# A change to a kernel

A Trainium2 kernel in Tile. Each change is traced through the code before it is run; then its result is given, and at the end why.

## The inputs

From the reference program:

~~~python
D_MODEL = 2048
BATCH = 1
SEQ = 256
DEPTH = 2
CHUNK = 64
Q_BLOCK = 128
N_MIXERS = 2
CONV_WIDTH = 31
N_HEADS = 16
QK_NOPE_DIM = 128
QK_ROPE_DIM = 64
V_HEAD_DIM = 128
Q_LORA_RANK = 512
KV_LORA_RANK = 512
D_FF = 4 * D_MODEL
ROPE_THETA = 10000.0
NORM_EPS = 1e-6
LN_EPS = 1e-5
N_CONV_LAYERS = (DEPTH + 1) // 2
N_MLA_LAYERS = DEPTH // 2
kernel_name = "hybrid_conformer_conv_mla_sqrelu_trunk"
_drawn_inputs = setup_inputs
def setup_inputs(seed: int = 0) -> dict:
    key = jax.random.key(seed)
    ks = iter(jax.random.split(key, 32))
    f32 = jnp.float32
    def dense(shape, fan_in):
        return jax.random.normal(next(ks), shape, f32) * (fan_in ** -0.5)
    def gain(shape):
        return 1.0 + 0.02 * jax.random.normal(next(ks), shape, f32)
    def bias(shape):
        return 0.02 * jax.random.normal(next(ks), shape, f32)
    Nc, Nm, D = N_CONV_LAYERS, N_MLA_LAYERS, D_MODEL
    x = jax.random.normal(next(ks), (BATCH, SEQ, D), f32)
    positions = jnp.broadcast_to(jnp.arange(SEQ, dtype=jnp.int32)[None, :], (BATCH, SEQ))
    return {
        "x": x,
        "positions": positions,
        "norm_mixer_g": gain((DEPTH, D)),
        "norm_mlp_g": gain((DEPTH, D)),
        "conv_w_pw1": dense((Nc, D, 2 * D), D),
        "conv_b_pw1": bias((Nc, 2 * D)),
        "conv_w_dw": dense((Nc, CONV_WIDTH, D), CONV_WIDTH),
        "conv_b_dw": bias((Nc, D)),
        "conv_ln_g": gain((Nc, D)),
        "conv_ln_b": bias((Nc, D)),
        "conv_w_pw2": dense((Nc, D, D), D),
        "conv_b_pw2": bias((Nc, D)),
        "mla_w_in": dense((Nm, D, Q_LORA_RANK + KV_LORA_RANK + QK_ROPE_DIM), D),
        "mla_q_norm_g": gain((Nm, Q_LORA_RANK)),
        "mla_kv_norm_g": gain((Nm, KV_LORA_RANK)),
        "mla_w_q_up": dense((Nm, Q_LORA_RANK, N_HEADS * (QK_NOPE_DIM + QK_ROPE_DIM)), Q_LORA_RANK),
        "mla_w_kv_up": dense((Nm, KV_LORA_RANK, N_HEADS * (QK_NOPE_DIM + V_HEAD_DIM)), KV_LORA_RANK),
        "mla_w_o": dense((Nm, N_HEADS * V_HEAD_DIM, D), N_HEADS * V_HEAD_DIM),
        "mlp_w1": dense((DEPTH, D, D_FF), D),
        "mlp_w2": dense((DEPTH, D_FF, D), D_FF),
        "final_norm_g": gain((D,)),
    }
def setup_inputs(seed=0):
    import zlib
    import numpy as np
    out = dict(_drawn_inputs(seed))
    spreads = {}
    factors = {'norm_mixer_g': 4.019,
     'conv_b_pw1': 4.105,
     'conv_ln_g': 3.94,
     'conv_ln_b': 4.626,
     'conv_b_pw2': 2.671,
     'mla_q_norm_g': 8.0,
     'mla_kv_norm_g': 8.0,
     'final_norm_g': 2.905}
    for name, (base, spread) in spreads.items():
        noise = np.random.default_rng([zlib.crc32(name.encode()), seed]).standard_normal(out[name].shape)
        drawn = base * np.exp(spread * noise) if base else spread * noise
        out[name] = __import__('jax').numpy.asarray(drawn.astype(out[name].dtype))
    for name, factor in factors.items():
        out[name] = (out[name] * factor).astype(out[name].dtype)
    return out
~~~

## The kernel

This version passes the check below. Parts that the changes do not touch are left out, as marked.

~~~python
import math
from contextlib import ExitStack
from fractions import Fraction
import concourse.bass as bass
import concourse.tile as tile
from concourse import mybir
from concourse._compat import with_exitstack
from concourse.masks import make_identity
F32 = mybir.dt.float32
F32R = mybir.dt.float32r
BF16 = mybir.dt.bfloat16
I32 = mybir.dt.int32
# ... lines 13 to 15 left out
P = 128
D = 2048
KC = D // P
T = 2
S = T * P
FF = 4 * D
NB = 512
NNB = D // NB
W = 31
PAD = W - 1
H = 16
DN = 128
DR = 64
DV = 128
QR = 512
KR = 512
CHUNK = 64
HALVES = 2
PAD_CONST = 24
PAD_SMALL = 16
PAD_RIGHT = 48
PAD_KV = 8
# ... lines 38 to 48 stand in the diff
N_WARM_GAP = 12
N_WARM_LN = (6, 13, 7, 13)
EPS = 1e-6
LN_EPS = 1e-5
SCALE = (DN + DR) ** -0.5
NEG = -1.0e30
TWO_PI = 2.0 * math.pi
def two_pi_parts(n, bits=6):
    rest = Fraction("6.283185307179586476925286766559005768394338798750")
    parts, lsb = [], Fraction(1, 8)
    for _ in range(n):
        q = (rest // lsb) * lsb
        parts.append(float(q))
        rest -= q
        lsb /= 1 << bits
    return parts
PI_PARTS = two_pi_parts(9)
@with_exitstack
# ... lines 67 to 92 left out
):
    nc = tc.nc
    PSUM = bass.MemoryType.PSUM
    const = ctx.enter_context(tc.tile_pool(name="const", bufs=1))
    main = ctx.enter_context(tc.tile_pool(name="main", bufs=1))
    wpool = ctx.enter_context(tc.tile_pool(name="wpool", bufs=2))
    small = ctx.enter_context(tc.tile_pool(name="small", bufs=2))
    psum, psum_cx = {}, [ExitStack()]
    def repool(name, **banks):
        psum_cx[0].close()
        psum_cx[0] = ExitStack()
        for kind, n in banks.items():
            psum[kind] = psum_cx[0].enter_context(tc.tile_pool(name=kind + name, bufs=n, space=PSUM, reuse_waits="tile"))
# ... lines 106 to 108 left out
    for i, eps in enumerate((EPS, LN_EPS)):
        eps_cols[eps] = pad_const[:, i : i + 1]
        nc.vector.memset(eps_cols[eps], eps)
    small.tile([P, PAD_SMALL], F32, tag="pad_small", name="pad_small", bufs=1)
    edge = ctx.enter_context(tc.tile_pool(name="edge", bufs=1, side="right"))
# ... lines 114 to 116 left out
    def nm(s):
        uid[0] += 1
        return f"{s}_{uid[0]}"
    def acc_tile():
        return psum["acc"].tile([P, NB], F32, tag="acc", name=nm("acc"))
    def tr_tile():
        return psum["tr"].tile([P, NB], F32, tag="tr", name=nm("tr"))
    def load(srcs, nj, parts=1):
        raw = wpool.tile([P, nj, sum(src.shape[-1] for src in srcs)], F32, tag="raw", name=nm("raw"), bufs=3)
        for h in range(parts):
            js = slice(h * nj // parts, (h + 1) * nj // parts)
            at = 0
            for src in srcs:
                nc.sync.dma_start(raw[:, js, at : at + src.shape[-1]], src[:, js, :])
                at += src.shape[-1]
        return raw
    def upper_half(raw, h):
        _, nj, cols = raw.shape
        js = slice(h * nj // 2, (h + 1) * nj // 2)
        hi = wpool.tile([P, nj // 2, cols], F32R, tag="hi", name=nm("hi"), bufs=WB)
        lo = wpool.tile([P, nj // 2, cols], F32R, tag="lo", name=nm("lo"), bufs=WB)
# ... lines 138 to 144 left out
    def split(raw, eng):
        half = raw.shape[1] // 2
        parts = [split_half(raw, h, eng) for h in range(2)]
        def at_j(j):
            hi, lo = parts[j // half]
            return hi[:, j % half, :], lo[:, j % half, :]
# ... lines 151 to 153 left out
    def rows(w, k0, nk, c0, n):
        return w[k0 * P : (k0 + nk) * P, c0 : c0 + n].rearrange(
            "(j p) n -> p j n", p=P
        )
    def mm3(ps, sh, sl, mh, ml, start, stop):
        nc.tensor.matmul(ps, sh, mh, start=start, stop=False)
        nc.tensor.matmul(ps, sl, mh, start=False, stop=False)
        nc.tensor.matmul(ps, sh, ml, start=False, stop=stop)
    def hi_part(ps, hi, scale=1.0):
        nc.scalar.activation(hi, ps, AF.Copy, scale=scale)
    def lo_part(ps, hi, lo, scale=None):
        if scale is None:
            nc.vector.tensor_tensor(lo, ps, hi.bitcast(F32), op=ALU.subtract)
        else:
            nc.vector.scalar_tensor_tensor(
                out=lo, in0=ps, scalar=scale, in1=hi.bitcast(F32), op0=ALU.mult, op1=ALU.subtract
            )
    def rsqrt(ms, n, eps, name, meanwhile=None):
# ... lines 172 to 174 left out
        nc.scalar.activation(t, ms, AF.Sqrt, bias=eps_cols[eps])
        nc.vector.tensor_scalar(v, ms, scalar1=eps, scalar2=None, op0=ALU.add)
        if meanwhile is not None:
# ... lines 178 to 186 left out
    def keep_warm(src, n):
        pt = acc_tile()
        for i in range(n):
            nc.tensor.transpose(pt[:, i % 4 * P : (i % 4 + 1) * P], src, ident)
# ... lines 191 to 198 left out
    def to_T(src, k0, hi, lo, gain):
        pt = tr_tile()
        for j in range(2):
            for t in range(T):
                nc.tensor.transpose(
                    pt[:, j * S + t * P : j * S + (t + 1) * P],
                    src[:, t, (k0 + j) * P : (k0 + j + 1) * P],
                    ident,
                )
        ps = [pt[:, j * S : (j + 1) * S] for j in range(2)]
        for j in range(2):
            hi_part(ps[j], hi(k0 + j), gain[:, k0 + j : k0 + j + 1])
        for j in range(2):
            lo_part(ps[j], hi(k0 + j), lo(k0 + j), gain[:, k0 + j : k0 + j + 1])
    repool("c", acc=4, tr=1, sum=3)
# ... lines 214 to 221 left out
    def stage_rows(pool, srcs, queue):
        stage = pool.tile([P, P], F32, tag="stage", name=nm("stage"), bufs=6)
        at = 0
        for v, r in srcs:
            queue.dma_start(stage[at : at + r, :], v.rearrange("a (c p) -> (a c) p", p=P))
            at += r
        return stage
    def turn(n, stage, pt):
        nc.tensor.transpose(pt[:, :n], stage[:n, :], ident[:n, :n])
    n_vecs, n_vecs2 = (sum(r for _, r in v) for v in (vec_rows, vec_rows2))
    vecs = const.tile([P, n_vecs + n_vecs2], F32, name="vecs")
    at, cols = 0, []
    for _, r in vec_rows + vec_rows2:
        cols.append(vecs[:, at : at + r])
        at += r
    g_mix, g_mlp, b_pw1, b_dw, ln_g, ln_b, g_q, g_kv = cols
# ... lines 238 to 240 left out
    def turn_block(n, gain, raw):
        def turn_squares(a, b):
            src = xs[32 * a : 32 * a + 32, :, n * NB : (n + 1) * NB].rearrange("p t (k b i) -> p b t k i", b=4, i=32)
# ... lines 244 to 249 left out
        return [lambda a=a, b=b: turn_squares(a, b) for a in range(4) for b in range(4)] + [
            lambda j=j: parts(j) for j in range(NB // P)
        ]
    steps = []
    def step(n=1000):
        while steps and n > 0:
            n -= 1
            steps.pop(0)()
    def right_pool(name, bufs):
        xt_cx[0].close()
        xt_cx[0] = ExitStack()
        return xt_cx[0].enter_context(tc.tile_pool(name=name, bufs=bufs, side="right", reuse_waits="tile"))
    ctx.callback(lambda: xt_cx[0].close())
    def open_xt(name):
        pool = right_pool(name, 1)
        xt[:] = [
            pool.tile([P, KC // NNB, 2 * S], F32R, name=nm("xt")) for _ in range(NNB)
# ... lines 267 to 271 left out
    scratch = main.tile([P, NB], F32, name="scratch")
    xh_kt = lambda k, t: xh(k)[:, t * P : (t + 1) * P]
    xl_kt = lambda k, t: xl(k)[:, t * P : (t + 1) * P]
    def residual_stage(last, gain, r_scale=None, raw=None, by_steps=()):
        ssq = small.tile([P, T, NNB + 1], F32, tag="ssq", name=nm("ssq")) if last else None
        def columns(n, half):
            return slice(n * NB + (half or 0) * NB // 2, (n + 1) * NB - (half == 0) * NB // 2)
        def add(n, ps, t, half=None):
            sl = columns(n, half)
            if r_scale is None:
                nc.vector.tensor_tensor(xs[:, t, sl], ps[t], xs[:, t, sl], op=ALU.add)
            else:
                nc.vector.scalar_tensor_tensor(
                    out=xs[:, t, sl], in0=ps[t], scalar=r_scale[:, t : t + 1], in1=xs[:, t, sl],
                    op0=ALU.mult, op1=ALU.add,
                )
        def prepare(n, only=None, half=None):
            sl = columns(n, half)
            if last:
# ... lines 291 to 293 left out
                elif gain is not None:
                    for j in range(2):
                        to_T(xs, 4 * n + 2 * j, xh, xl, gain)
                for t in range(T) if only is None else [only]:
                    i = n + (half or 0)
# ... lines 299 to 302 left out
    def product_A(w, k_lo, nk, hi, lo, add, prepare, blocks=range(NNB), due=(), finish=None, before=None):
        due = list(due)
        for n in blocks:
            ps = [acc_tile() for _ in range(T)]
            n_end = 3 if finish is not None and n == blocks[-1] else 0
            wjs = []
            def products(u, t, to_end=True):
                for j in range(4):
                    k = 4 * u + j
                    mm3(ps[t], hi(k, t), lo(k, t), *wjs[u](j), k == 0, k == nk - 1 - 4 * (not to_end))
            for u in range(nk // 4):
                wjs.append(load_split([rows(w, k_lo + 4 * u, 4, n * NB, NB)], 4))
                if u < nk // 4 - n_end:
                    for j in range(4):
                        k = 4 * u + j
                        for t in range(T):
                            mm3(ps[t], hi(k, t), lo(k, t), *wjs[u](j), k == 0, k == nk - 1)
                while due:
# ... lines 321 to 324 left out
            if n_end:
                for t in range(T):
                    halves = t == T - 1
                    for u in range(nk // 4 - n_end, nk // 4 - halves):
                        products(u, t, not halves)
                    add(n, ps, t)
                    if not halves:
                        prepare(n, t)
                    else:
                        h = NB // 2
                        for c in range(2):
                            o = acc_tile()[:, :h]
# ... lines 337 to 343 left out
            else:
                for t in range(T):
                    add(n, ps, t)
                due.append(n)
        while due:
            prepare(due.pop(0))
    def mlp(layer, ssq, next_gain, finish=None, before=None, beside=None):
        with ExitStack() as cx:
            mp = cx.enter_context(tc.tile_pool(name=f"mp{layer}", bufs=1, reuse_waits="tile"))
# ... lines 353 to 355 left out
            turned = None if next_gain is None else mp.tile([P, NB // P, S], F32, name=nm("turned"))
            for hf in range(HALVES):
                hh, hl = [], []
                for g in range(nkh // 4):
                    ps = [acc_tile() for _ in range(4)]
                    c0 = (hf * nkh + 4 * g) * P
                    for u in range(KC // 4):
                        if u == KC // 4 - 1:
                            step()
                        wj = load_split([rows(mlp_w1[layer], 4 * u, 4, c0, NB)], 4)
                        for j in range(4):
                            k = 4 * u + j
                            wh, wl = wj(j)
                            for b in range(4):
                                bs = slice(b * P, (b + 1) * P)
                                nc.tensor.matmul(ps[b], wh[:, bs], xhl(k), start=k == 0, stop=False)
                                nc.tensor.matmul(ps[b][:, :S], wl[:, bs], xh(k), start=False, stop=k == KC - 1)
                        step(6)
                    if beside is not None and g == 2:
                        beside(mp)
                        beside = None
                    gh = mp.tile([P, 4, S], F32R, tag="gh", name=nm("gh"), bufs=nkh // 4)
                    gl = mp.tile([P, 4, S], F32R, tag="gl", name=nm("gl"), bufs=nkh // 4)
                    for b2 in range(2):
                        v = mp.tile([P, 2, S], F32, tag="v", name=nm("v"), bufs=2)
                        for b in range(2):
                            o = ps[2 * b2 + b]
# ... lines 383 to 388 left out
                    hh.append(gh)
                    hl.append(gl)
# ... lines 391 to 393 left out
                nssq, add, prepare = residual_stage(
                    hf == HALVES - 1, next_gain, r2, turned, () if turned is None else range(NNB - 1)
                )
                product_A(
# ... lines 398 to 404 left out
                    finish=(lambda t: finish(nssq, t)) if finish is not None and hf == HALVES - 1 else None,
# ... lines 406 to 408 left out
    with ExitStack() as cx:
        cv = cx.enter_context(tc.tile_pool(name="cv", bufs=1, reuse_waits="tile"))
        cv2 = cx.enter_context(tc.tile_pool(name="cv2", bufs=2, reuse_waits="tile"))
        NW = W * KC // 4
        w_dw = const.tile([P, W * KC], F32, name="w_dw")
        X_PARTS = [(0, D // 2, 3 * D // 4, D), (0, D // 2, 7 * D // 8, D)]
        X_PARTS = [list(zip(c, c[1:])) for c in X_PARTS]
# ... lines 416 to 430 left out
        def conv_load(n):
# ... lines 432 to 437 left out
            elif n < NU + KC // 2:
                raws[n] = load([rows(conv_w_pw2[0], 2 * (n - NU), 2, 0, 2 * NB)], 2)
        def conv_half(n, h):
            if n < NU + KC // 2:
                wjs[n, h] = split_half(raws[n], h, nc.gpsimd if n <= NU else nc.vector)
        def conv_split(n):
            conv_half(n, 0)
            conv_half(n, 1)
        def conv_w(n, j):
            half = raws[n].shape[1] // 2
            hi, lo = wjs[n, j // half]
            return hi[:, j % half, :], lo[:, j % half, :]
        def conv_mm(c, k0, nk=4, terms=((0, 0), (0, 1), (1, 0))):
            for k in range(k0, k0 + nk):
                w = conv_w(UC * c + k // 8, k % 8)
                for b in range(2):
                    bs = slice(b * P, (b + 1) * P)
                    for i, j in terms:
                        nc.tensor.matmul(
                            pss[c][b][:, :S], w[i][:, bs], (xh, xl)[j](k), start=k == i + j == 0,
                            stop=k == KC - 1 and i == 1,
                        )
# ... lines 460 to 466 stand in the diff
            sg = cv2.tile([P, S], F32, tag="sg", name=nm("sg"), bufs=1)
            va, ga = pss.pop(c)
            nc.scalar.activation(sg, ga[:, :S], AF.Sigmoid, bias=b_pw1[:, KC + c : KC + c + 1])
            if c in (0, KC - 1):
                nc.vector.scalar_tensor_tensor(
                    out=ub[:, PAD:], in0=va[:, :S], scalar=b_pw1[:, c : c + 1], in1=sg, op0=ALU.add, op1=ALU.mult
                )
            else:
                vb = cv2.tile([P, S], F32, tag="vb", name=nm("vb"), bufs=1)
                nc.scalar.activation(vb, va[:, :S], AF.Identity, bias=b_pw1[:, c : c + 1])
                nc.gpsimd.tensor_tensor(ub[:, PAD:], vb, sg, op=ALU.mult)
        def product(c, w, bias=None):
            pr = cv2.tile([P, S], F32, tag="tp", name=nm("tp"), bufs=W - LAST_PE - LAST_DVE + 5)
            if bias is None:
                nc.scalar.activation(pr, ubs[c][:, w : w + S], AF.Copy, scale=tap(c, w))
            else:
                nc.scalar.activation(pr, ubs[c][:, w : w + S], AF.Identity, bias=bias, scale=tap(c, w))
            return pr
        def diag(c, w):
            dg = cv2.tile([P, P], F32, tag="dg", name=nm("dg"), bufs=LAST_PE)
            nc.scalar.activation(dg, ident, AF.Copy, scale=tap(c, w))
            return dg
        dgs, last_sum = [], []
        def last_products(w0, w1):
            for w in range(w0, w1):
                nc.tensor.matmul(
# ... lines 493 to 519 stand in the diff
            )
        def dve_step(c, i):
            if i == 2:
                del left[c]
# ... lines 524 to 556 stand in the diff
                    fill.pop(0)()
                    turns["last"] = None
                    continue
                pick = (free or ready)[0]
                dve_step(*pick)
                turns["last"] = pick
                n += 1
            for f in fill:
                f()
        def to_tokens(c):
            if c % 2 == 0:
                cts[c // 2] = acc_tile() if c == KC - 2 else tr_tile()
            ct = cts[c // 2]
            for t in range(T):
                q = 2 * t + c % 2
                nc.tensor.transpose(
                    ct[:, q * P : (q + 1) * P], ca[:, c, t * P : (t + 1) * P], ident
                )
        def ln_stats(c):
            p, ct = c // 2, cts[c // 2]
            steps = []
            for t in range(T):
                cs = ct[:, t * S : (t + 1) * S]
                if p < KC // 2 - 2:
                    mean, m2 = stats[:, t, p, 1:2], stats[:, t, p, 2:3]
                    nc.scalar.activation(scratch[:, :S], cs, AF.Copy, scale=1.0 / S, accum_out=mean)
                    nc.scalar.activation(scratch[:, :S], cs, AF.Square, bias=mean, scale=-1.0, accum_out=m2)
                else:
                    at = 2 * p - KC // 2 + 2
                    out = stats[:, t, at : at + 2, :].rearrange("p a b -> p (a b)")
                    steps.append(lambda out=out, cs=cs: nc.vector.bn_stats(out, cs))
            return steps
        for n in range(3):
            conv_load(n)
        w_rows = []
        for i in range(4):
            w_rows.append(cv.tile([P, P], F32, tag="stage", name=nm("stage"), bufs=6))
            taps = conv_w_dw[0].rearrange("w (c p) -> (w c) p", p=P)[i * NW : (i + 1) * NW, :]
            nc.sync.dma_start(w_rows[i][:NW, :], taps)
        with tc.manual_schedule():
            warm(AF.Sqrt)
            misc = acc_tile()
            turn(n_vecs, vecs_rows, misc)
            nc.vector.tensor_copy(vecs[:, :n_vecs], misc[:, :n_vecs])
            xst = cv.tile([P, NNB, 6], F32, name="xst")
            xsq = cv.tile([P, 3], F32, name="xsq")
            xmv = cv.tile([P, 2], F32, name="xmv")
            ms0 = cv.tile([P, T], F32, name="ms0")
            for i, (c0, c1) in enumerate(X_PARTS[1]):
                nc.scalar.activation(xn[:, 1, c0:c1], xs[:, 1, c0:c1], AF.Square, accum_out=xsq[:, i : i + 1])
            for n in range(NNB):
                nc.vector.bn_stats(xst[:, n, :], xs[:, 0, n * NB : (n + 1) * NB])
# ... lines 609 to 625 stand in the diff
            for t in range(T):
                turn0(range(8, 12), t)
            busy(N_WARM[2])
            nc.vector.tensor_tensor(xsq[:, 0:1], xsq[:, 0:1], xsq[:, 1:2], op=ALU.add)
            nc.vector.bn_aggr(xmv, xst.rearrange("p a b -> p (a b)"))
            nc.vector.scalar_tensor_tensor(
                out=ms0[:, 0:1], in0=xmv[:, 0:1], scalar=xmv[:, 0:1], in1=xmv[:, 1:2], op0=ALU.mult, op1=ALU.add
            )
            nc.vector.tensor_scalar(
                ms0[:, 1:2], xsq[:, 2:3], scalar1=xsq[:, 0:1], scalar2=1.0 / D, op0=ALU.add, op1=ALU.mult
            )
            r0 = rsqrt(ms0, T, EPS, "n")
            for t in range(T):
                nc.tensor.transpose(
                    misc[:, t * P : (t + 1) * P], r0[:, t : t + 1].broadcast_to([P, P]), ident
                )
            r_row = xn[:, 0, 0:S]
            nc.vector.tensor_copy(r_row, misc[:, :S])
            conv_half(0, 0)
            pss[0] = [acc_tile() for _ in range(2)]
            for i in range(N_WARM[3]):
                nc.tensor.transpose(pss[0][1][:, :P], ident, ident)
            def scaled(*ks):
                for k in ks:
                    nc.vector.scalar_tensor_tensor(
                        out=where[k], in0=where[k], scalar=g_mix[0][:, k : k + 1], in1=r_row,
                        op0=ALU.mult, op1=ALU.mult,
                    )
# ... lines 654 to 669 stand in the diff
            upper(g[0])
            lower(g[0])
            upper(g[1])
            scaled(2)
            lower(g[1])
            scaled(3)
            conv_mm(0, 0, 2, upper_x)
# ... lines 677 to 702 stand in the diff
            for c in range(1, KC + 1):
                n = UC * c
                conv_load(n + 3)
                if c == 4:
# ... lines 707 to 717 stand in the diff
                    uppers = [upper_half(raws[NU + 1], h) for h in range(2)]
                    c = KC - 1
                    nc.vector.tensor_tensor(half(c), pcs[c][0], sides[c][0], op=ALU.add)
                    nc.vector.tensor_tensor(ca[:, c, :], last_sum[0], halves[c], op=ALU.add)
                    conv_load(n + 4)
                    break
                pss[c] = [acc_tile() for _ in range(2)]
                if c > 1:
                    conv_half(n + 1, 0)
# ... lines 727 to 748 stand in the diff
            to_tokens(KC - 2)
            to_tokens(KC - 1)
            for f in ln_stats(KC - 1):
                f()
            keep_warm(ident, N_WARM_LN[1])
            mv = small.tile([P, T, 2], F32, tag="mv", name=nm("mv"))
            for t in range(T):
                nc.vector.bn_aggr(mv[:, t, :], stats[:, t, :, :].rearrange("p a b -> p (a b)"))
            repool("m", acc=6, tr=2)
            mean, scale = (tr_tile()[:, :S] for _ in range(2))
            def spread(dst, src):
                for t in range(T):
                    nc.tensor.transpose(dst[:, t * P : (t + 1) * P], src(t).broadcast_to([P, P]), ident)
            spread(mean, lambda t: mv[:, t, 0:1])
            def ln_op(k, n, row, op):
                o = ca[:, k : k + n, :]
                row = row.rearrange("p (a n) -> p a n", a=1).broadcast_to([P, n, S])
                nc.vector.tensor_tensor(o, o, row, op=op)
# ... lines 767 to 769 left out
            spread(scale, lambda t: rl[:, t : t + 1])
            ps2 = [[acc_tile() for _ in range(T)] for _ in range(2)]
            def ln_norm(k, n=2):
                ln_op(k, n, mean, ALU.subtract)
                ln_op(k, n, scale, ALU.mult)
            def ln_swish(k, n=2):
                for j in range(k, k + n):
                    nc.scalar.activation(
                        ca[:, j, :], ca[:, j, :], AF.Silu, bias=ln_b[:, j : j + 1], scale=ln_g[:, j : j + 1]
# ... lines 779 to 786 left out
            ln_op(0, 1, scale, ALU.mult)
# ... lines 788 to 796 left out
            for m in range(NP):
# ... lines 798 to 801 left out
                for j in range(2):
# ... lines 803 to 805 left out
                    late = {0: 1, 2: 2}.get(k)
                    groups = [terms] if late is None else [terms[:late] + terms[late + 1 :], [terms[late]]]
                    for g, group in enumerate(groups):
                        for b in range(2):
                            bs = slice(b * NB, (b + 1) * NB)
                            for t in range(T):
                                for i, (x_kt, w) in enumerate(group):
# ... lines 813 to 816 left out
                conv_split(NU + m + 2)
                conv_load(NU + m + 5)
                for q in {NP - 3: (0, 1, 4), NP - 2: (5, 2, 3), NP - 1: (6, 7)}.get(m, ()):
                    t, i = divmod(q, NNB)
                    sl = slice(i * NB, (i + 1) * NB)
                    nc.vector.tensor_tensor(xs[:, t, sl], xs[:, t, sl], b2[:, sl], op=ALU.add)
        ssq, add, prepare = residual_stage(True, g_mlp[0], raw=ca[:, : NB // P, :], by_steps=(2, 3))
# ... lines 824 to 830 left out
    def rotary_tables(pool):
        place = pool.tile([P, 2, S], F32, tag="v", name=nm("v"), bufs=2).rearrange("p a n -> p (a n)")
        at = [0]
        def room(n):
            at[0] += n
            return place[:, at[0] - n : at[0]]
# ... lines 837 to 850 left out
        def turns(dst, src, unit):
# ... lines 852 to 859 left out
        turns(k1, an, BIG)
# ... lines 861 to 865 left out
        turns(k2, an2, 1.0)
# ... lines 867 to 884 left out
    with ExitStack() as cx:
        at = cx.enter_context(tc.tile_pool(name="at", bufs=1, reuse_waits="tile"))
        at2 = cx.enter_context(tc.tile_pool(name="at2", bufs=2, reuse_waits="tile"))
        def rope(dst, src, t, nh, eng):
# ... lines 889 to 891 left out
            m = [at2.tile([P, 4, HR], F32, tag=f"m{i}", name=nm("m"), bufs=1)[:, :nh, :] for i in range(4)]
# ... lines 893 to 905 left out
        def unit(key, srcs, shape):
            pieces[key] = len(units)
            units.append((srcs, shape))
# ... lines 909 to 930 left out
        for m in range(H // 2):
            unit(("o", m), [rows(mla_w_o[0], 2 * m, 2, 0, 2 * NB)], [P, 2, 2 * NB])
        raws, parts = {}, {}
        def u_load(n):
            if n < len(units):
                srcs, shape = units[n]
                raw = raws[n] = wpool.tile(shape, F32, tag="raw", name=nm("raw"), bufs=3)
                for i, src in enumerate(srcs):
# ... lines 939 to 945 left out
        def w_at(key, j):
            n = pieces[key]
            half = units[n][1][1] // 2
            hi, lo = parts[n, j // half]
            return hi[:, j % half, :], lo[:, j % half, :]
        def start_unit(key, h):
            n = pieces[key]
            pending.append((n + LOOK, h))
        pending = []
        def prefetch(n=9):
            while pending and n > 0:
# ... lines 957 to 961 left out
        pad_kv = at.tile([P, PAD_KV], F32, name="pad_kv")
        nc.gpsimd.memset(pad_kv, 0.0)
        kvh = at.tile([P, KR // P, S], F32R, name="kvh")
        kvl = at.tile([P, KR // P, S], F32R, name="kvl")
        qh = at.tile([P, QR // P, S], F32R, name="qh")
        ql = at.tile([P, QR // P, S], F32R, name="ql")
        kpA = at.tile([P, S], F32R, name="kpA")
        kpB = at.tile([P, S], F32R, name="kpB")
        qpB = [at.tile([P, HG, S], F32R, name=f"qpB{i}") for i in range(2)]
# ... lines 971 to 981 left out
        pad_o = at.tile([P, PAD_O], F32, name="pad_o")
        nc.gpsimd.memset(pad_o, 0.0)
        oh = at.tile([P, H, S], F32R, name="oh")
        ol = at.tile([P, H, S], F32R, name="ol")
# ... lines 986 to 1004 left out
        def kv_piece(g, i, c):
# ... lines 1006 to 1011 left out
            po = acc_tile()
# ... lines 1013 to 1029 left out
        def qn_piece(g, i):
# ... lines 1031 to 1035 left out
            o = acc_tile()[:, :S]
# ... lines 1037 to 1043 left out
        def qp_piece(g, t):
            key = ("qp", g)
            start_unit(key, t)
            o = acc_tile()[:, : HG * DR]
# ... lines 1048 to 1056 left out
            later.append([4 if g == 0 else 3, lambda: qp_parts(qp, hl)])
        later = []
        def piece(work):
            due = list(later)
# ... lines 1061 to 1069 left out
        def qp_turn(g, m):
            pt = tr_tile()
            for i in range(2):
                for t in range(T):
                    nc.tensor.transpose(
                        pt[:, i * S + t * P : i * S + (t + 1) * P],
# ... lines 1076 to 1081 left out
            o = pt.rearrange("p (i n) -> p i n", i=2)
# ... lines 1083 to 1093 left out
        sides = [(0, 0, P), (1, P, S)]
        scs, prs, zss, pTs = {}, {}, {}, {}
        def scores(h):
            g, i = divmod(h, HG)
            ss = scs[h] = acc_tile()
# ... lines 1099 to 1101 left out
            for t, at_, n in sides:
# ... lines 1103 to 1108 left out
            for t, at_, n in sides:
                nc.vector.tensor_reduce(mx[:, t : t + 1], ss[:, at_ : at_ + n], axis=AX.X, op=ALU.max)
            nc.vector.tensor_scalar(mx, mx, scalar1=-SCALE, scalar2=None, op0=ALU.mult)
            for t, at_, n in sides:
                nc.scalar.activation(
                    pr[:, at_ : at_ + n], ss[:, at_ : at_ + n], AF.Exp, bias=mx[:, t : t + 1], scale=SCALE,
                    accum_out=zs[:, t : t + 1],
                )
        def weights(h):
            pr, zs = prs[h], zss.pop(h)
            nc.vector.reciprocal(zs, zs)
            for t, at_, n in sides:
                q = pr[:, at_ : at_ + n]
                nc.vector.tensor_scalar(q, q, scalar1=zs[:, t : t + 1], scalar2=None, op0=ALU.mult)
        def weights_turn(h):
            pr = prs.pop(h)
            pt = tr_tile()
            for b in range(3):
                nc.tensor.transpose(pt[:, b * P : (b + 1) * P], pr[:, b * P : (b + 1) * P], ident)
            pT = pTs[h] = gp[0].tile([P, 3 * P], F32, tag="pT", name=nm("pT"))
            nc.scalar.activation(pT, pt[:, : 3 * P], AF.Copy)
        def values(h):
            g, i = divmod(h, HG)
            pT = pTs.pop(h)
            vs = slice(i * DV, (i + 1) * DV)
            o = acc_tile()[:, :S]
            nc.tensor.matmul(o, vvs[g][:, 0, vs], pT[:, :S], start=True, stop=False)
            nc.tensor.matmul(o[:, P:], vvs[g][:, 1, vs], pT[:, S:], start=False, stop=True)
            hi_part(o, oh[:, h, :])
            lo_part(o, oh[:, h, :], ol[:, h, :])
# ... lines 1139 to 1141 left out
        def o_piece(k):
            m, j = divmod(k, 2)
            if k == 0:
                ps_o.extend([[acc_tile() for _ in range(T)] for _ in range(2)])
            start_unit(("o", m), j)
            wh, wl = w_at(("o", m), j)
            for b in range(2):
                bs = slice(b * NB, (b + 1) * NB)
                for t in range(T):
                    mm3(ps_o[b][t], oh_kt(k, t), ol_kt(k, t), wh[:, bs], wl[:, bs], k == 0, k == H - 1)
        with tc.manual_schedule():
# ... lines 1153 to 1158 left out
            ckv = at.tile([P, T, KR + DR], F32, tag="cx", name="ckv")
            ps = [[acc_tile() for _ in range(2)] for _ in range(T)]
            for k in range(KC):
# ... lines 1162 to 1167 left out
                for t in range(T):
                    for i in range(2):
                        ns = slice(i * NKV, (i + 1) * NKV)
                        mm3(ps[t][i][:, :NKV], xh_kt(k, t), xl_kt(k, t), wh[:, ns], wl[:, ns], k == 0, k == KC - 1)
            for t in range(T):
                for i in range(2):
                    nc.scalar.activation(
                        ckv[:, t, i * NKV : (i + 1) * NKV], ps[t][i][:, :NKV], AF.Copy, scale=r[:, t : t + 1]
                    )
            ps = [acc_tile() for _ in range(T)]
            for k in range(KC):
# ... lines 1179 to 1183 left out
                for t in range(T):
                    mm3(ps[t], xh_kt(k, t), xl_kt(k, t), wh, wl, k == 0, k == KC - 1)
                if k == 0:
                    sq = squares(ckv, KR)
                if k == 3:
                    normed(ckv, KR, sq)
                    kps = []
                    for t in range(T):
                        kp = at2.tile([P, 1, DR], F32, tag="kp", name=nm("kp"), bufs=1)
# ... lines 1193 to 1197 left out
                        kps.append(hhl.rearrange("p a b -> p (a b)").bitcast(F32))
# ... lines 1199 to 1202 left out
                if k == 13:
                    pt = tr_tile()
                    for t in range(T):
                        nc.tensor.transpose(pt[:, t * P : (t + 1) * P], kps[t][:, : 2 * DR], ident)
                        nc.tensor.transpose(pt[:DR, S + t * P : S + (t + 1) * P], kps[t][:, 2 * DR :], ident)
                    nc.scalar.activation(kpA, pt[:, :S], AF.Copy)
                    nc.scalar.activation(kpB[:DR, :], pt[:DR, S:], AF.Copy)
            cq = at.tile([P, T, QR], F32, tag="cx", name="cq")
            for t in range(T):
                nc.scalar.activation(cq[:, t, :], ps[t], AF.Copy, scale=r[:, t : t + 1])
            sq = squares(cq, QR)
            gp.append(right_pool("gp", 2))
# ... lines 1215 to 1238 left out
            for g in range(NG):
                for i in range(HG):
# ... lines 1241 to 1251 left out
                    if h > 1:
                        values(h - 2)
# ... lines 1254 to 1260 left out
                elif g + 2 == NG:
                    work = [lambda k=k: o_piece(k) for k in range(H - HG)]
            weights_turn(H - 1)
            values(H - 2)
            for k in (H - 4, H - 3):
                o_piece(k)
            values(H - 1)
# ... lines 1268 to 1271 left out
        ssq, add, prepare = residual_stage(
            True, g_mlp[1], raw=cq.rearrange("p t n -> p (t n)").rearrange("p (k s) -> p k s", s=S), by_steps=(2, 3)
        )
# ... lines 1275 to 1278 left out
    with tc.tile_pool(name="fin", bufs=1, reuse_waits="tile") as fp:
        gf = fp.tile([P, D], F32, name="gf")
        nc.scalar.dma_start(gf, final_norm_g.rearrange("(a n) -> a n", a=1).partition_broadcast(P))
        def gained(t, n):
            sl = slice(n * NB, (n + 1) * NB)
            nc.vector.tensor_tensor(xs[:, t, sl], xs[:, t, sl], gf[:, sl], op=ALU.mult)
        def finish(ssq, t):
# ... lines 1286 to 1295 left out
            nc.scalar.activation(w, ssq[:, t, n : n + 1], AF.Sqrt, scale=1.0 / D, bias=part[t])
# ... lines 1297 to 1302 left out
            cuts = [0, NB // 2, NB, 2 * NB, 3 * NB, D]
            for i, (c0, c1) in enumerate(zip(cuts, cuts[1:])):
# ... lines 1305 to 1309 left out
                elif i in (1, 3):
                    nc.scalar.activation(ob, ob, AF.Copy, scale=y)
# ... lines 1312 to 1314 left out
                if i in (1, 3) and t == T - 1:
                    stores.append((dst, ob))
# ... lines 1317 to 1321 left out
        def before(ssq):
            for t in range(T):
# ... lines 1324 to 1326 left out
                part.append(m)
# ... lines 1328 to 1335 left out
def kernel(**inputs):
# ... lines 1337 to 1343 left out
    for name, a in given.items():
        arrays[f"in_{name}"] = a
        args.append(nc.dram_tensor(f"in_{name}", a.shape, mybir.dt.from_np(a.dtype), kind="ExternalInput").ap())
    args.append(nc.dram_tensor("out_0", (1, S, D), F32, kind="ExternalOutput").ap())
# ... lines 1348 to 1351 left out
~~~

## The check

Each version is built for the chip and then run in the instruction-level simulator with its race detector on. The run must end, and the outputs must be finite and agree with the reference within bounds. A version can fail by a data race, a semaphore race, a deadlock, NaN or inf, wrong values, a read of memory that it has not written, or a refusal by the build. The simulator fills memory that was never written with NaN and refuses most reads of bytes that still belong to an earlier tile. Tile gives a tile its slot at its first write; tiles of one tag take their slots in the order in which the code first writes them, while other ready work may be reordered; a deadlock over slots is found when the kernel is built. The race detector takes semaphore waits and drains, with what follows from them, as order. Queue order serves between TensorE's matmuls and transposes, except in the row-tile case below; on another engine it does not order a compute instruction's write after an earlier compute instruction's read, whatever the distance. It also counts as data races, when nothing orders them, two engines on one PSUM bank and 32-partition quadrant, reads included; two matmuls from different row tiles of one tiling mode into one bank and quadrant; and two Pool instructions in which different Q7 cores both read or both write the same 16 partitions, the cores being counted from each operand's start partition. A wait on an engine's compute instruction covers its earlier compute instructions. Most reads of SBUF or PSUM bytes last written under another tensor's name are refused, padding included.

## Change 1, to the kernel above

~~~diff
--- before.py
+++ after.py
@@ -38,11 +38,9 @@
 PAD_O = 56
 WB = 6
 LOOK = WB // 2 - 1
-SIDE = {0: 1, 1: 1, KC - 3: 3, KC - 2: 6}
-OPEN = {0: 1, KC - 2: 8}
-LEAD = {0: 1, 1: 2, KC - 2: 2, KC - 1: W}
+SIDE = {KC - 3: 2, KC - 2: 6}
 SECOND_END = {KC - 2: 8}
-SIDE_ALL, OPEN_ALL, LEAD_ALL = 2, 6, 11
+SIDE_ALL, SECOND_END_ALL, JOIN_AT = 1, 5, 9
 LAST_PE, LAST_DVE = 15, 6
 FILL_AT = 14
 N_WARM = (5, 0, 16, 12)
@@ -460,7 +458,9 @@
         pss, ubs, pcs, cts, sides, left = {}, {}, {}, {}, {}, {}
         tap = lambda c, w: w_dw[:, w * KC + c : w * KC + c + 1]
         def sum_tile():
-            return psum["sum"].tile([P, NB], F32, tag="sum", name=nm("sum"))
+            return psum["sum"].tile([P, NB], F32, tag="sum", name=nm("sum"), bufs=2)
+        def sum2_tile():
+            return psum["sum"].tile([P, NB], F32, tag="sum2", name=nm("sum2"), bufs=1)
         def glu(c):
             ub = ubs[c] = cv2.tile([P, PAD + S], F32, tag="ub", name=nm("ub"), bufs=3)
             (nc.vector if c in (0, KC - 1) else nc.gpsimd).memset(ub[:, 0:PAD], 0.0)
@@ -493,27 +493,31 @@
                     last_sum[0], dgs[w], ubs[KC - 1][:, w : w + S], start=w == 0, stop=w == LAST_PE - 1
                 )
         def start_sum(c, w0=0):
-            pcs[c] = [sum_tile()[:, :S] for _ in range(2 if c < KC - 1 else 1)]
-            nc.scalar.activation(
-                pcs[c][0], ubs[c][:, w0 : w0 + S], AF.Identity, bias=b_dw[:, c : c + 1], scale=tap(c, w0)
-            )
+            pcs[c] = [sum_tile()[:, :S]] + [sum2_tile()[:, :S]] * (c < KC - 1)
+            for i, ps in enumerate(pcs[c]):
+                nc.scalar.activation(
+                    ps, ubs[c][:, w0 + i : w0 + i + S], AF.Identity, bias=0.0 if i else b_dw[:, c : c + 1],
+                    scale=tap(c, w0 + i),
+                )
         def start_sides(c, n):
-            sides[c] = [product(c, w) for w in range(1, 1 + n)]
-            left[c] = list(range(1 + n, W))
+            sides[c] = [product(c, w) for w in range(2, 2 + n)]
+            left[c] = list(range(2 + n, W))
         def start_last():
             c = KC - 1
-            last_sum.append(acc_tile()[:, :S])
+            last_sum.append(sum2_tile()[:, :S])
             keep_warm(ident, N_WARM_GAP)
             last_products(0, LAST_PE // 2)
             start_sum(c, LAST_PE)
             sides[c] = [product(c, w) for w in range(LAST_PE + 1 + LAST_DVE, W)]
         def side_sum(c):
-            ps = sides[c][c == KC - 2 :]
+            ps = sides[c]
             step = 1
             while step < len(ps):
                 for i in range(0, len(ps) - step, 2 * step):
                     nc.gpsimd.tensor_tensor(ps[i], ps[i], ps[i + step], op=ALU.add)
                 step *= 2
+        def side_join(c):
+            nc.gpsimd.tensor_tensor(halves[c], halves[c], sides[c][0], op=ALU.add)
         def add_tap(out, c, w, base):
             nc.vector.scalar_tensor_tensor(
                 out=out, in0=ubs[c][:, w : w + S], scalar=tap(c, w), in1=base, op0=ALU.mult, op1=ALU.add
@@ -524,33 +528,31 @@
                 nc.vector.tensor_tensor(ca[:, c, :], pcs[c][0], halves.pop(c), op=ALU.add)
                 return
             w = left[c].pop(0)
-            ends = i == 1 and len(left[c]) < SECOND_END.get(c, 2)
-            add_tap(half(c) if ends else pcs[c][i], c, w, pcs[c][i] if i == 0 or c in second else sides[c][0])
-            if i == 1:
-                second.add(c)
-            if ends and c == KC - 2:
-                nc.gpsimd.tensor_tensor(halves[c], halves[c], sides[c][1], op=ALU.add)
+            ends = i == 1 and len(left[c]) == second_end(c)
+            add_tap(half(c) if ends else pcs[c][i], c, w, pcs[c][i])
             if c == KC - 1 and not left[c]:
                 del left[c]
-        second, turns, halves = set(), {}, {}
+        turns, halves = {}, {}
+        second_end = lambda c: SECOND_END.get(c, SECOND_END_ALL)
         def half(c):
             halves[c] = cv2.tile([P, S], F32, tag="half", name=nm("half"), bufs=2)
             return halves[c]
-        def dve_taps(n_open, newest=None, fill=()):
+        def dve_taps(newest, fill=()):
             n, fill = 0, list(fill)
-            lead = LEAD.get(newest, LEAD_ALL)
-            while sum(len(v) + 1 for v in left.values()) > n_open:
+            while len(left) > 1 or newest in left and (newest == KC - 1 or len(left[newest]) > second_end(newest)):
                 ready = []
                 for c in sorted(left):
-                    m, end = len(left[c]), SECOND_END.get(c, 2)
+                    m = len(left[c])
                     if c == KC - 1:
                         ready += [(c, 0)]
-                    elif m > end:
-                        ready += [(c, 0)] + [(c, 1)] * (c != newest or n >= lead)
-                    else:
-                        ready += [(c, 1 if m == end else 0 if m else 2)]
+                    elif c < newest:
+                        ready += [(c, 0)] if m else [(c, 2)] * (n >= JOIN_AT or len(left) == 1)
+                    elif m > second_end(c) + 1:
+                        ready += [(c, 0), (c, 1)]
+                    elif m > second_end(c):
+                        ready += [(c, 1)]
                 last = turns.get("last")
-                if last is not None and newest is not None and last[0] < newest and 1 < n < lead:
+                if last is not None and last[0] < newest:
                     ready.sort(key=lambda r: r[0] != newest)
                 free = [r for r in ready if r != last and not (r[1] == 2 and last is not None and last[0] == r[0])]
                 if fill and (not free or n >= FILL_AT):
@@ -609,17 +611,19 @@
             def busy(n):
                 for _ in range(n):
                     nc.tensor.transpose(misc[:, 3 * P :], ident, ident)
-            groups = [[0], [1]] + [[k, k + 1] for k in range(2, KC, 2)]
-            where, banks = {}, {}
-            def bank(k0, pt):
-                for i in range(2):
-                    banks[k0 + i] = pt
-                    where[k0 + i] = pt[:, i * S : (i + 1) * S]
+            groups = [[0], [1]] + [[k, k + 1] for k in range(2, 10, 2)] + [[10], [11], [12, 13], [14, 15]]
+            where, tiles = {}, {}
+            def bank(pt, *ks):
+                tiles[ks[0]] = pt
+                for i, k in enumerate(ks):
+                    where[k] = pt[:, i * S : (i + 1) * S]
             def turn0(ks, t):
                 for k in ks:
                     nc.tensor.transpose(where[k][:, t * P : (t + 1) * P], xs[:, t, k * P : (k + 1) * P], ident)
-            for i in range(6):
-                bank(2 * i, tr_tile() if i == 0 else sum_tile() if i < 4 else acc_tile())
+            for k in range(2):
+                bank(acc_tile() if k else tr_tile(), k, k + 10)
+            for k in range(2, 10, 2):
+                bank(sum_tile() if k < 6 else sum2_tile() if k == 6 else acc_tile(), k, k + 1)
             for t in range(T):
                 turn0(range(8), t)
                 busy(N_WARM[t])
@@ -654,16 +658,17 @@
             def part(ks, p):
                 return xt[ks[0] // 4][:, ks[0] % 4 : ks[0] % 4 + len(ks), p * S : (p + 1) * S]
             def turned(ks):
-                at = ks[0] % 2 * S
-                return banks[ks[0]][:, at : at + len(ks) * S].rearrange("p (a n) -> p a n", n=S)
+                if len(ks) == 1:
+                    return where[ks[0]].rearrange("p (a n) -> p a n", a=1)
+                return tiles[ks[0]].rearrange("p (a n) -> p a n", n=S)
             def upper(ks):
                 nc.scalar.activation(part(ks, 0), turned(ks), AF.Copy)
             def lower(ks):
                 nc.vector.tensor_tensor(part(ks, 1), turned(ks), part(ks, 0).bitcast(F32), op=ALU.subtract)
             g = groups
             first, upper_x, lower_x, last = ((0, 0), (0, 1)), ((0, 0),), ((0, 1),), ((1, 0),)
-            def late_turn(k0, pt):
-                bank(k0, pt)
+            def late_turn(k0):
+                bank(sum_tile(), k0, k0 + 1)
                 for t in range(T):
                     turn0((k0, k0 + 1), t)
             scaled(0, 1)
@@ -677,26 +682,25 @@
             conv_half(0, 1)
             conv_load(3)
             vecs2_rows = stage_rows(cv, vec_rows2, nc.sync)
-            conv_mm(0, 0, 1, lower_x)
-            conv_mm(0, 1, 1, lower_x)
-            late_turn(12, tr_tile())
+            conv_mm(0, 0, 2, lower_x)
             conv_mm(0, 0, 2, last)
-            for i in range(2, 9):
+            for i in range(2, len(g)):
                 upper(g[i])
-                if i < 8:
+                if i < len(g) - 1:
                     scaled(*g[i + 1])
                 lower(g[i])
-                if i in (2, 4, 5, 6, 7, 8):
-                    conv_half(*{2: (1, 0), 4: (1, 1), 5: (2, 0), 6: (2, 1), 7: (3, 0), 8: (3, 1)}[i])
-                if i == 2:
-                    late_turn(14, sum_tile())
-                if i == 8:
-                    vt, wt = sum_tile(), tr_tile()
+                if i in (2, 4, 5, 7):
+                    conv_half(*{2: (1, 0), 4: (1, 1), 5: (2, 0), 7: (2, 1)}[i])
+                if i in (2, 3):
+                    late_turn(8 + 2 * i)
+                if i == len(g) - 1:
+                    conv_split(3)
+                    vt, wt = sum2_tile(), tr_tile()
                     turn(n_vecs2, vecs2_rows, vt)
                     for j in range(4):
                         nc.tensor.transpose(wt[:, j * NW : (j + 1) * NW], w_rows[j][:NW, :], ident[:NW, :NW])
-                conv_mm(0, 2 * i - 2, 2, first)
-                conv_mm(0, 2 * i - 2, 2, last)
+                conv_mm(0, g[i][0], len(g[i]), first)
+                conv_mm(0, g[i][0], len(g[i]), last)
             nc.vector.tensor_copy(vecs[:, n_vecs:], vt[:, :n_vecs2])
             nc.vector.tensor_copy(w_dw, wt[:, : 4 * NW])
             conv_load(4)
@@ -707,11 +711,12 @@
                     nc.sync.dma_start(b2, conv_b_pw2[0:1, :].partition_broadcast(P))
                 glu(c - 1)
                 if c == KC:
+                    side_join(KC - 2)
                     start_last()
                     to_tokens(KC - 3)
                     last_products(LAST_PE // 2, LAST_PE)
                     left[KC - 1] = list(range(LAST_PE + 1, LAST_PE + 1 + LAST_DVE))
-                    dve_taps(0, KC - 1, ln_stats(KC - 3))
+                    dve_taps(KC - 1, ln_stats(KC - 3))
                     side_sum(KC - 1)
                     for h in range(2):
                         wjs[NU, h] = lower_half(*uppers[h], nc.gpsimd)
@@ -727,22 +732,23 @@
                 start_sum(c - 1)
                 start_sides(c - 1, SIDE.get(c - 1, SIDE_ALL))
                 if c > 1:
+                    side_join(c - 2)
                     conv_half(n + 1, 1)
-                if c > 3 and c % 2:
-                    ln_stats(c - 4)
                 if c == KC - 1:
                     uppers = [upper_half(raws[NU], h) for h in range(2)]
                 side_sum(c - 1)
-                dve_taps(OPEN.get(c - 1, OPEN_ALL), c - 1)
+                dve_taps(c - 1)
                 conv_load(n + 4)
                 conv_mm(c, 0, 8)
                 if c < KC - 1:
                     conv_split(n + 2)
+                if c > 2:
+                    to_tokens(c - 3)
+                    if c % 2 == 0:
+                        ln_stats(c - 3)
                 conv_mm(c, 8)
                 if c > KC - 4:
                     dgs.extend(diag(KC - 1, w) for w in range(len(dgs), min(len(dgs) + 8, LAST_PE)))
-                if c > 2:
-                    to_tokens(c - 3)
                 conv_mm(c, 12)
             warm(AF.Sqrt)
             keep_warm(ident, N_WARM_LN[0])
~~~

### Trace

1. The diff, hunk by hunk.
 - Constants: `OPEN` and `LEAD` go. `SIDE` is 2 for chunk 13, 6 for 14, else 1. `SECOND_END` is 8 for 14, else 5. `JOIN_AT` is 9.
 - PSUM: pool `sum` (3 banks) now holds tag `sum` with bufs=2 and new tag `sum2` with bufs=1.
 - `start_sum` starts both partial sums on ScalarE with taps 0 and 1. `start_sides` begins at tap 2. `last_sum` moves from `acc` to `sum2`. A Pool `side_join` is new.
 - `dve_step`/`dve_taps`: new end rule, new loop condition, new ready rules.
 - Prologue: new groups, bank sharing and late turns.
 - Main loop: `side_join` calls, with `to_tokens` and `ln_stats` moved earlier.

2. Do the banks fit? `acc=4, tr=1` plus 2+1 is 8 banks of 2 KiB, the full count. This closes.

3. Prologue tiles. acc: `misc`, (1,11), (8,9), `pss[0][0]`, `pss[0][1]`. The fifth to be first written, `pss[0][0]`, takes `misc`'s slot; its last printed read, `tensor_copy(r_row, misc[:, :S])`, stands before.
 At i=2, `upper(g[2])` and `lower(g[2])` precede `late_turn(12)`, which takes the slot of (2,3). At i=3, `late_turn(14)` takes that of (4,5), just finished. At i=9, `vt` takes (6,7), finished at i=4, and `wt` takes (0,10), finished at i=6. No tile waits on a later instruction.

4. Prologue indices. The groups are 0, 1, 2-3, 4-5, 6-7, 8-9, 10, 11, 12-13, 14-15: ten, and together `conv_mm(0, g[i][0], len(g[i]), ...)` covers 2 to 15. `turned` of one k views 256 columns as [P,1,256], matching `part`; a pair views 512 as [P,2,256].
 Unit 1's first half (k 8 to 11) is split at i=2 and its second at i=4, before i=5 and i=8. The six `hi` slots hold halves (0,0) to (2,1); `conv_split(3)` at i=9 reuses those of unit 0, read for k 0 to 7 by i=4. This closes.

5. `start_sum`: is every operand legal? `ubs[c][:, 1:257]` lies inside 286 columns. The output is fp32 in PSUM, which ScalarE may write. `bias=0.0` with Identity is an immediate; the Trainium skill (ScalarE: Activation LUTs) allows immediate scale and bias. For chunk 15 the expression `[sum2_tile()[:, :S]] * (c < KC - 1)` still calls `sum2_tile()`, then drops it. That tile is never written, and a slot is given only at first write, so `last_sum` keeps its bank.

6. Tap counts. A middle chunk has taps 0 and 1 in `start_sum`, 2 in a product, and 28 in `left` (3 to 30). Chunk 13 has two products and 27 left. Chunk 14 has products 2 to 7 and 23 left (8 to 30). Chunk 15 has 0 to 14 on TensorE, 15 in `start_sum`, 16 to 21 in `left` and 22 to 30 in products. Each adds to 31.
 `side_sum` for six products gives 0+1, 2+3, 4+5, then 0+2, then 0+4: complete.

7. Second sums. For the newest chunk with m > end+1 both kinds are ready; at m = end+1 only `(c, 1)` is. So the step that reaches `len(left[c]) == second_end(c)` is always i=1 and writes `half(c)` once. After it no i=1 step exists for that chunk, so `sum2` frees before the next `start_sum`. The add takes one PSUM input, `pcs[c][i]`, and one SBUF input, which the one-PSUM-input limit of VectorE permits.

8. Middle trip, c=7. `start_sum(6)` needs a `sum` slot. Chunk 5 is open; chunk 4 closed in `dve_taps(5)` because `len(left) > 1` kept that loop running. `side_join(5)` reads `halves[5]`, made in `dve_taps(5)`, and precedes `dve_taps(6)`, which issues (5,2). `half` has two slots, for 5 and 6. First trip: `dve_taps(0)` has `left = {0: 28}` and runs down to 5. Both close.

9. Tokens. At c, `to_tokens(c - 3)` needs chunk c-3 closed, which happened in `dve_taps(c-2)`. `ln_stats` at even c from 4 to 14 covers chunks 1 to 11, all with p<6 and hence on ScalarE; 13 and 15 are served at the end. The single tr bank is read before the next even chunk takes it.
 The `tp` ring of 15: before chunk 15 there are 13+2+6 = 21 products, so its nine reuse indices 6 to 14, all of chunks up to 13 and already joined.

10. Last trip, `dve_taps(KC - 1, ...)`. Does it finish chunk 14 as well as chunk 15? On entry `left = {14: 8 taps, 15: 6 taps}`, so chunk 14 needs 8 taps and the (14,2) join.
 When the last pick is of chunk 14 or less, the sort puts chunk 15 first. When it is (15,0), that entry is excluded from `free`, leaving (14,0). The picks are 15, 14, 15, 14 and so on.
 Pick 11 is the sixth of chunk 15. By then chunk 14 has had five: 3 taps remain, plus the join. `fill` does not intervene, since `free` is never empty and n < 14.
 At pick 11 the line `if c == KC - 1 and not left[c]: del left[c]` leaves `left = {14: 3 taps}`.

11. The loop test is then `len(left) > 1`, which is 1 > 1, false, or `newest in left`, which asks for 15, false. The loop ends, and `for f in fill: f()` runs only the statistics of chunk 13. The clause `or len(left) == 1` in the ready rule would release (14,2), but the loop never enters that state with chunk 15 gone. The old condition, a sum of remaining work above 0, did continue.
 No later printed line takes taps 28 to 30 of chunk 14 or writes its convolution sum to `ca[:, 14, :]`; the code after the call adds only for `c = KC - 1`.

12. The consumer: `to_tokens(KC - 2)` transposes `ca[:, 14, :]`, then `ln_stats(KC - 1)` takes its statistics, and normalisation and Silu feed pointwise 2. 128 of 2048 channels carry no convolution result.
 What those bytes hold depends on the allocation of `ca` and `xn`, in left-out lines. Both have 4096 fp32 per partition: `ca` 16x256, `xn` 2x2048. If they are views of one tile, chunk 14 is `xn[:, 1, 1536:1792]`, which the Square activations over `X_PARTS[1]` fill with finite squares of x. That gives finite wrong numbers. If `ca` is its own tile, the read is of bytes never written, hence NaN or a refusal. A 16 KiB tile kept only for discarded squares and `r_row` would be odd, so sharing is the likelier case, but no printed line proves it.

13. `last_sum` in `sum2`: its previous user, `pcs[14][1]`, ended in `dve_taps(14)`. Its matmuls start at w=0 and stop at w=14 with no other group in that bank. This closes.

14. Weighing. Slots, banks and prologue order close, so neither deadlock nor race is expected. The early exit of the last `dve_taps` is certain on every schedule, because it is decided while the code is traced. The forecast is a run that ends with chunk 14 missing from the convolution: wrong finite values most likely, with an unwritten read as the alternative.

Verdict before the run: it gives wrong values (chance of passing: 5 in 100).

### Result

The version read memory that it had not written, or went out of bounds.

~~~text
RuntimeError: Attempt to read data for sbuf tensor ca_117 (id: 20) accessed memory that's potentially conflicting with
  - xn_115 (line 419, id: 18)
~~~

## Trying a fix

Steps 10 to 12 found it: the last `dve_taps` stops with three taps and the join of chunk 14 undone. The refused tensor is `ca_117` (id 20). Its unwritten columns still carry `xn_115` (id 18, line 419): overlapping storage, refused rather than read as finite values.

~~~diff
--- before.py
+++ after.py
@@ -540,5 +540,5 @@
         def dve_taps(newest, fill=()):
             n, fill = 0, list(fill)
-            while len(left) > 1 or newest in left and (newest == KC - 1 or len(left[newest]) > second_end(newest)):
+            while len(left) > (newest < KC - 1) or newest in left and len(left[newest]) > second_end(newest):
                 ready = []
                 for c in sorted(left):
~~~

For `newest == KC - 1` the loop now runs until `left` is empty: after chunk 15 goes, (14,0) is ready three times, then (14,2) through `len(left) == 1`, so `ca[:, 14, :]` is written before its transposes. Earlier trips keep their old test. The two fill steps may run between these picks, and chunk 13's tokens stand ready. Slots stay as traced; the main risk is a hidden fault in later, left-out lines. Chance of passing: 90 in 100.

The patched version passed the check.

The pass confirms that closing chunk 14 removes the refusal; the patched version was not run on a chip. The patch cures the fault, adds no order beyond the owed steps, and gives up nothing of the change. The forecast's "then (14,2) through `len(left) == 1`" is off: n is 14 there, so `n >= JOIN_AT` already releases the join. The printed message does not name the refused reader.

## Why change 1 failed

The deciding rule is the check's: most reads of bytes last written under another tensor's name are refused, whatever finite values they hold. Before the change, the last call passed `n_open` as 0, and `sum(len(v) + 1 for v in left.values()) > n_open` counted every open chunk's taps plus one, so chunk 14 kept the loop going through its join.

A chip would be harmed as well: by the code, 128 channels would enter the layer norm as stale data instead of convolution results (not run).

The trace in hindsight. Steps 10 and 11 reached the real fault, and their counts hold. Step 12 turned it into the wrong outcome. It weighed "If they are views of one tile" against "If `ca` is its own tile", and took the first as likelier because "A 16 KiB tile kept only for discarded squares and `r_row` would be odd".

The case it skipped is two separately named tensors over the same bytes. That case fits the reuse it argued for just as well, and the check states what follows: "Most reads of SBUF or PSUM bytes last written under another tensor's name are refused, padding included." Reuse of space was therefore no argument for finite values; only one shared name was. The message shows two tensors, `xn_115` and `ca_117`; the lines that allocate them are left out. Two of the three layouts end in a refusal or NaN, so a missing write pointed first to that. Step 14 carried the same preference into the forecast.

To carry over. When a change rewrites the exit test of a work-list loop, run the last call by hand until one entry is deleted and check that the others still keep it going. If a write is lost, forecast a refused read as the likeliest outcome, unless the stale bytes are known to carry the same tensor name.
